# A change to a kernel

A Trainium2 kernel in raw Bass. Each change is traced through the code before it is run; then its result is given, and at the end why.

## The inputs

From the reference program:

~~~python
D_MODEL = 1024
BATCH = 1
SEQ = 128
DEPTH = 1
DEC_BATCH = 1
DEC_SEQ = 512
PAST_LEN = 256
GRID_W = 64
N_HEADS = 8
KV_HEADS = 2
Q_PER_KV = N_HEADS // KV_HEADS
HEAD_DIM = 64
ATTN_WIDTH = N_HEADS * HEAD_DIM
KV_WIDTH = KV_HEADS * HEAD_DIM
Q_BLOCK = 128
ROPE_THETA = 10000.0
ROPE_PAIRS = HEAD_DIM // 4
R_HEADS = 8
R_HEAD_DIM = 64
R_WIDTH = R_HEADS * R_HEAD_DIM
DECAY_RANK = 64
ICLR_RANK = 64
GATE_RANK = 128
R_IN_WIDTH = 3 * R_WIDTH + DECAY_RANK + ICLR_RANK + GATE_RANK
IN_WIDTH = ATTN_WIDTH + 2 * KV_WIDTH + R_IN_WIDTH + 2 * D_MODEL
D_FF = 2816
N_MOD = 6
NORM_EPS = 1e-6
GN_EPS = 64e-5
DECAY_OFFSET = 0.5
kernel_name = "hybrid_dit_attn_rwkv7_prefix_step"
~~~

The reference program's inputs, by name, type and shape:

~~~text
x_prompt: float32 [1, 128, 1024]
x_sample: float32 [1, 512, 1024]
cache_k: float32 [1, 1, 2, 256, 64]
cache_v: float32 [1, 1, 2, 256, 64]
state_rwkv: float32 [1, 1, 2, 8, 64, 64]
c: float32 [1, 1024]
c_ctx: float32 [1024]
w_ada: float32 [1, 1024, 6144]
b_ada: float32 [1, 6144]
norm1_g: float32 [1, 1024]
w_in: float32 [1, 1024, 4608]
q_norm_g: float32 [1, 64]
k_norm_g: float32 [1, 64]
rwkv_conv: float32 [1, 3, 1792]
rwkv_w0: float32 [1, 2, 512]
rwkv_w2: float32 [1, 2, 64, 512]
rwkv_a0: float32 [1, 2, 512]
rwkv_a2: float32 [1, 2, 64, 512]
rwkv_g2: float32 [1, 128, 512]
rwkv_k_k: float32 [1, 512]
rwkv_k_a: float32 [1, 512]
rwkv_r_k: float32 [1, 8, 64]
rwkv_ln_g: float32 [1, 512]
rwkv_ln_b: float32 [1, 512]
w_attn_br: float32 [1, 512, 1024]
w_rwkv_br: float32 [1, 512, 1024]
w_out: float32 [1, 1024, 1024]
norm2_g: float32 [1, 1024]
ffn_up: float32 [1, 1024, 5632]
ffn_conv: float32 [1, 3, 5632]
ffn_down: float32 [1, 2816, 1024]
final_norm_g: float32 [1024]
~~~

## The kernel

This version passes the check below. Parts that the changes do not touch are left out, as marked.

~~~python
from contextlib import ExitStack
import numpy as np
import concourse.bass as bass
from concourse import mybir
ALU = mybir.AluOpType
ACT = mybir.ActivationFunctionType
F32 = mybir.dt.float32
F32R = mybir.dt.float32r
I32 = mybir.dt.int32
AX = mybir.AxisListType.X
ds = bass.ds
P = 128
D = 1024
KD = D // P
T = 640
LAT, CTX = 512, 128
# ... lines 17 to 20 left out
NT = T // P
# ... lines 22 to 29 left out
LEVELS = (2, 4, 8, 16)
CH = 64
QK = 2 * 2 * 768 + 2 * 4 * LAT
QA = QK + 2 * P + 7 * 2 * 192
NC = T // CH
NG = 5
# ... lines 36 to 40 left out
    at, n = {}, 0
# ... lines 42 to 44 left out
        at[name] = n
        n += w
    return at, n
def const_columns():
    at, n = {}, 0
    for name, w in (("ident", P), ("sel", 2), ("blk", P), ("rot", P), ("i64", CH), ("mar", 4 * CH), ("near", 2 * CH),
                    ("lev", len(LEVELS) * 2 * CH), ("last", 2 * CH), ("reset", T), ("cos", LAT), ("sin", LAT),
                    ("heads", 8)):
        at[name] = n
        n += w
    return at, n
def constants():
    at, n = const_columns()
# ... lines 58 to 62 left out
    put("ident", (r == c) * 1.0)
# ... lines 64 to 73 left out
    put("i64", np.concatenate([np.eye(CH)] * 2))
    r, c = i[:, None] % CH, np.arange(CH)[None, :]
    put("mar", np.stack([np.stack([r < c, r <= c], 1), np.stack([r > c, r >= c], 1)], 1) * 1.0)
    put("near", np.stack([(r // 2 == c // 2) & (r < c), (r // 2 == c // 2) & (r > c)], 1) * 1.0)
    def half(a, m):
        return a % (2 * m) >= m
    lev = []
    for m in LEVELS:
        same = r // (2 * m) == c // (2 * m)
        lev.append(np.stack([same & half(r, m) & ~half(c, m), same & ~half(r, m) & half(c, m)], 1))
    put("lev", np.stack(lev, 1) * 1.0)
    put("last", np.stack([~half(r, 32) & half(c, 32), half(r, 32) & ~half(c, 32)], 1) * 1.0)
    put("reset", np.broadcast_to((np.arange(T) % CH != 0) * 1.0, (P, T)))
# ... lines 87 to 94 left out
class Steps:
# ... lines 96 to 103 left out
    def last(self, ins):
        self.need(self.do(ins))
    def enter(self, i, per):
        self.before, self.per = self.n + 0, per
# ... lines 108 to 112 left out
def build(nc, io):
# ... lines 114 to 128 left out
    def sb(name, shape, dt=F32):
        n = 4 * int(np.prod(shape[1:]))
        t = nc.alloc_sbuf_tensor_at(name, shape, dt, offset=spot[0])
        spot[0] += (n + 31) // 32 * 32
        assert spot[0] <= top, (name, spot[0])
        return t
    def sem(name):
        return ctx.enter_context(nc.semaphore(name))
    ps = ctx.enter_context(nc.psum_tensor("ps", [P, 8, 512], F32))
    psf = ps[:, :, :].rearrange("p b n -> p (b n)")
    def bank(b, n=512, off=0):
        return psf[:, b * 512 + off:b * 512 + off + n]
# ... lines 141 to 158 left out
    whi, wlo = zip(*[[sb(f"{name}{s}", [P, WEL], F32R) for name in ("whi", "wlo")] for s in range(2)])
# ... lines 160 to 188 left out
    def attention_inputs(at, name):
# ... lines 190 to 192 left out
        k, q0, q1, kc, v = (qa[:, a:b] for a, b in zip(edges, edges[1:]))
# ... lines 194 to 228 left out
    late_tb = spot[0]
    assert late_tb <= qa_at
    spot[0] = qa_at
    uc = [sb(f"uc{s}", [P, 3, T]) for s in range(2)]
    kt = [sb(f"kt{s}", [P, 2, T]) for s in range(2)]
    last_tb = spot[0]
    spot[0] += 4 * T
    bt = [sb(f"bt{s}", [P, 2, T]) for s in range(2)]
    ecs = [sb(f"ecs{s}", [P, 2, 3 * NC]) for s in range(2)]
    ex = [sb(f"ex{s}", [P, 2 * 3 * NC]) for s in range(2)]
    kfc = [sb(f"kfc{s}", [P, 2]) for s in range(2)]
    ar = [ar0, sb("ar1", [P, 2, NC, 2, CH])]
    hpw = [sb(f"hpw{s}", [P, 4 * P]) for s in range(2)]
# ... lines 242 to 247 stand in the diff
        out = []
        for j in range(9):
            if it:
                spot[0] = early_tb + 4 * T * j if j < 6 else last_tb if j == 8 else late_tb + (4 * ESIZE + 31) // 32 * 32 * (j - 6)
            elif j == 0:
                spot[0] = after_ring
            out.append(sb(f"tb{it}_{j}", [P, ESIZE if j in (6, 7) else T]))
            assert it or spot[0] <= norm_end
        return out
    tbs = [temporaries(it) for it in range(2)]
    spot[0] = ring_at
    akm, abm, bkt, rm = ([[], []] for _ in range(4))
    for g in (1, 0):
        for name, made in (("akm", akm), ("abm", abm), ("bkt", bkt)):
            for s in range(2):
                made[s].insert(0, sb(f"{name}{s}_{g}", [P, 2, 2, 2, CH]))
        if g:
            tm = [sb(f"tm{s}", [P, 2, 2, CH]) for s in range(2)]
# ... lines 266 to 277 stand in the diff
    spot[0] = ring_half
    ep = [[ysum[s][:, :, :].rearrange("p t n -> p (t n)")] + [sb(f"ep{s}_{j}", [P, T]) for j in range(1, 4)] for s in range(2)]
    spot[0] = qa_used_at
    bhi, blo = (sb(name, [P, 6, TP], F32R) for name in ("branch_hi", "branch_lo"))
    blo67 = [sb(f"branch_lo{k}", [P, TP], F32R) for k in (6, 7)]
    staged = [b[:, :].bitcast(F32) for b in blo67]
    gld_at = 8 * 18132
    assert spot[0] <= gld_at
    spot[0] = after_ring
    bhi67 = [sb(f"branch_hi{k}", [P, TP], F32R) for k in (6, 7)]
    bhi, blo = ([b[:, k, :] for k in range(6)] + [x[:, :] for x in more] for b, more in ((bhi, bhi67), (blo, blo67)))
    assert spot[0] <= after_ring + 2 * 2592
    spot[0] = gld_at
# ... lines 291 to 328 left out
    ident, sel, blk1, rotm = cc("ident"), cc("sel", 2), cc("blk"), cc("rot")
    i64 = cc("i64", CH)
    mar = cc("mar", 4 * CH).rearrange("p (d n) -> p d n", d=2)
    near = cc("near", 2 * CH).bitcast(I32).rearrange("p (d n) -> p d n", d=2)
    lev = cc("lev", len(LEVELS) * 2 * CH).bitcast(I32).rearrange("p (l d n) -> p l d n", l=len(LEVELS), d=2)
    last = cc("last", 2 * CH).bitcast(I32).rearrange("p (d n) -> p d n", d=2)
# ... lines 335 to 340 left out
        at = b * 512 + FLAT
# ... lines 342 to 346 left out
    def steps_of(ap, n=2):
        return ap.rearrange("p (d q n) -> p d q n", d=2, q=n)
# ... lines 349 to 377 left out
    rw_ld = [[sem(f"rwkv_loaded{it}_{s}") for s in range(2)] for it in range(2)]
# ... lines 379 to 381 left out
    pe_g = [sem(f"chunk_products{s}") for s in range(2)]
    dv_g = [sem(f"chunk_vector{s}") for s in range(2)]
    ac_g = [sem(f"chunk_scalar{s}") for s in range(2)]
    po_g = [sem(f"chunk_levels{s}") for s in range(2)]
# ... lines 386 to 409 left out
    LAGGED = ("P0", "U0", "S0", "Y0", "P1", "U1", "S1", "Y1")
    PE_ST = ["KB", "KA", "P0", "H1", "U0", "G1", "S0", "Y0", "H2", "G2", "P1", "H3", "U1", "G3", "S1", "Y1", "H4", "G4",
             "TR", "H5", "G5"]
    DV_ST = ["AB", "R0", "T0", "AK", "C1", "V1", "S0", "C2", "V2", "C3", "V3", "S1", "Y1", "C4", "V4", "V5"]
    AC_ST = ["P0", "H1", "U0", "H2", "P1", "H3", "U1", "Y1", "H4", "TR", "H5"]
    PO_ST = ["R0"]
    ADDED = (0, 3, 4)
    def in_order(names):
        for r in range(NG + 1):
            for name in names:
                g = r - (name in LAGGED)
                none = name == "S1" and g == NG - 1 or name == "Y1" and (
                    names is DV_ST and g not in ADDED or names is AC_ST and g in ADDED[1:])
                if 0 <= g < NG and not none:
# ... lines 424 to 427 left out
    for names in (PE_ST, DV_ST, AC_ST, PO_ST):
        COUNT[id(names)] = {stage: n + 1 for n, stage in enumerate(in_order(names))}
    def at_stage(names, it, g, name):
        count = COUNT[id(names)]
        return it * len(count) + count[g, name]
    def tile_of(g, d):
        return NT - 1 if g == 0 else g - 1 if d == 0 else NG - 1 - g
    def chunk_of(g, d, q):
        return 2 * tile_of(g, d) + (q if d == 0 else 1 - q)
# ... lines 437 to 439 left out
        at = 1024 * ((n + 1) % 3)
        return psf[:, at:at + 768]
    def place_of(g, d):
        return d if tile_of(g, 0) <= tile_of(g, 1) else 1 - d
    def columns_of(s, first, second, n=1):
        return ex[s][:, first:second + 1:second - first].unsqueeze(2).broadcast_to([P, 2, CH])
    @block.sync
    def _(sp):
# ... lines 448 to 470 left out
        for it in range(2):
            for s in range(2):
                sp.wait_ge(dv_g[s], at_stage(DV_ST, it, 0, "S1"))
# ... lines 474 to 526 left out
    def _(gp):
# ... lines 528 to 545 left out
        gp.dma_start(qa_s[:, QK:QA], qa_made[:, QK:QA]).then_inc(qa_st[1], 16)
        gp.wait_ge(kv_st, 32)
        gp.wait_ge(qa_st[0], 16)
        for s in range(2):
            gp.wait_ge(u_st[s], 16 * 6)
        gp.wait_ge(qa_st[1], 32)
        u_of = u_s.rearrange("(j h) p n -> h p j n", j=3)
        for s in range(2):
            gp.dma_start(hpw[s][:, :], hpw_d[s]).then_inc(rw_ld[0][s], 16)
            gp.dma_start(uc[s][:, :, :], u_of[s]).then_inc(rw_ld[0][s], 16)
        def presets(it, groups=range(NG)):
            for g, name, s in paired(PO_ST):
                if g not in groups:
                    continue
# ... lines 560 to 566 stand in the diff
                    gp.wait_ge(tile_done, 2 * BLK_BR)
                    presets(0, (0,))
                gp.wait_ge(tile_evac, 2 * i + s + 2 * (NBLK_U + NBLK_Q) + 3)
                gp.dma_start(gate_s[i, :, s, :], gout[s][:, :]).then_inc(g_st[s], 16)
        presets(0, range(1, NG))
        for s in range(2):
            gp.wait_ge(po_g[s], len(COUNT[id(PO_ST)]))
        for p in range(2):
            gp.memset(q2f[p][64:128], 0.0).then_inc(q2_zero, 1)
        gp.wait_ge(q2_zero, 2)
        for s in range(2):
            gp.wait_ge(g_st[s], 16 * NBLK_G)
        phase_over(gp, 2)
        phase_over(gp, 3)
# ... lines 581 to 590 left out
        gp.wait_ge(pe_g[0], at_stage(PE_ST, 1, NG - 1, "Y1"))
# ... lines 592 to 600 left out
    def _(pe):
        def dense_tile(s, j, ks, xh, xl, outs, width, stop=True):
            for n, k in enumerate(ks):
                hi = whi[s][:, k * width + j * P:k * width + j * P + P]
                lo = wlo[s][:, k * width + j * P:k * width + j * P + P]
                first, last = n == 0, n == len(ks) - 1
                for w, x in ((hi, xl[n]), (lo, xh[n]), (hi, xh[n])):
                    for o, v in zip(outs, halves(x)):
                        mm = pe.matmul(o, w, v, start=first, stop=last and w is hi and x is xh[n])
                    first = False
# ... lines 611 to 620 left out
        def dense_first(b, rows, xh, xl):
            pe.wait_ge(lo_done, b + 1)
            pe.wait_ge(hi_done, b + 1)
            for k in range(KD):
                pe.wait_ge(h_done, rows + k + 1)
                for j in range(2):
                    hi = whi[b % 2][:, k * 256 + j * P:k * 256 + j * P + P]
                    lo = wlo[b % 2][:, k * 256 + j * P:k * 256 + j * P + P]
                    for q, (w, x) in enumerate(((hi, xl[k]), (lo, xh[k]), (hi, xh[k]))):
                        for o, v in zip(out_halves(2 * j), halves(x)):
# ... lines 631 to 642 left out
        def square_sum(x, outs, first, last):
            for o, v in zip(outs, halves(x)):
                mm = pe.matmul(o, onesr[:, :].bitcast(F32), v, start=first, stop=last)
# ... lines 646 to 682 left out
        def turn_v():
            pe.wait_ge(arot_used, 5)
            for t in range(NT):
                src = qkv[:, 5, (L0 + t * P if t < 4 else C0):(L0 + t * P if t < 4 else C0) + P]
                mm = pe.transpose(bank(7 - t // 4, P, P * (t % 4)), src, ident)
# ... lines 688 to 695 left out
        def chunk_stage(it, g, name, s):
            b0, b1, b2, b3 = range(4 * s, 4 * s + 4)
            half = [slice(64 * h, 64 * h + 64) for h in range(2)]
            q = int(name[1]) if name in LAGGED else None
            def dv(n, gg=g):
                pe.wait_ge(dv_g[s], at_stage(DV_ST, it, gg, n))
            def ac(n, gg=g):
                pe.wait_ge(ac_g[s], at_stage(AC_ST, it, gg, n))
            def tokens(d, q):
                c = chunk_of(g, d, q)
                return slice(CH * c, CH * c + CH)
            def state(n):
                return smid[s] if g == 0 else si[s][(2 * g - 2 + n) % 2]
            first = g == 0 and q == 0
            if name in ("KB", "KA"):
# ... lines 711 to 716 left out
                b, src = (b1, bt[s]) if name == "KB" else (b0, kt[s])
                for d in range(2):
                    for q in range(2):
                        for r in half:
                            mm = pe.matmul(bank(b, P, P * (2 * d + q))[r], src[r, d, tokens(d, q)],
                                           ar[s][r, d, chunk_of(g, d, q), :, :].rearrange("p a n -> p (a n)"),
                                           start=True, stop=True)
            elif name == "TR":
                if g > 0:
                    dv("S1", g - 1)
                else:
                    ac_turned(it, s)
                for d in range(2):
# ... lines 730 to 756 stand in the diff
                    if g == 1:
                        pe.wait_ge(sl_done, it + 1)
                    elif g > 1:
# ... lines 760 to 780 stand in the diff
                    out = bank(b2, CH, 2 * P + CH * d)
                    if not first:
                        for r in half:
                            pe.matmul(out[r], ident[r, r], state(q)[r, d, :], start=True, stop=False)
                    for r in half:
                        pe.matmul(out[r], bkt[s][g % 2][r, d, q, 1, :], vt64[s][r, chunk_of(g, d, q), :], start=first, stop=False)
                    for r in half:
                        mm = pe.matmul(out[r], bkt[s][g % 2][r, d, q, 0, :], uw[s][r, d, :], start=False, stop=True)
            else:
                ac(f"U{q}")
                if q == 0 and g > 0:
                    if g - 1 in ADDED:
                        dv("Y1", g - 1)
                    else:
# ... lines 795 to 801 stand in the diff
                        mm = pe.matmul(out[r], uw[s][r, d, :], abm[s][g % 2][r, d, q, 1, :], start=False, stop=first)
                    if not first:
                        for r in half:
                            mm = pe.matmul(out[r], state(q)[r, d, :], ar[s][r, d, c, 1, :], start=False, stop=True)
            mm.then_inc(pe_g[s], 1)
        def ac_turned(it, s):
            pe.wait_ge(vt_turned[s], it + 1)
        def turn_values(it, s):
            for c in range(NC):
                for h in range(2):
                    r = slice(64 * h, 64 * h + 64)
                    mm = pe.matmul(bank(4 * s + 2 if it else 4 + 2 * s, CH, CH * c)[r], uc[s][r, 2, CH * c:CH * c + CH], ident[r, r], start=True,
                                   stop=True)
            mm.then_inc(pe_vt[s], 1)
        def chunks(it):
# ... lines 817 to 821 left out
            for g, name, s in paired(PE_ST):
# ... lines 823 to 825 left out
            for j in range(4):
                for s in range(2):
                    if j == 0:
                        pe.wait_ge(dv_g[s], at_stage(DV_ST, it, NG - 1, "Y1"))
# ... lines 830 to 849 left out
        def prepare_product(it, n):
# ... lines 851 to 855 left out
            else:
# ... lines 857 to 860 left out
                rows = slice(64 * low, 64 * low + 64)
# ... lines 862 to 889 left out
        def row_scores(n):
# ... lines 891 to 894 left out
            for keys in (slice(0, 512), slice(512, 768)):
# ... lines 896 to 899 left out
        def lse_turn(half, b):
            pe.wait_ge(lse_done, half + 1)
            for qt in range(4):
                mm = pe.matmul(bank(b, P, P * qt)[64:128], lse_cols[:, qt, :], ident, start=True, stop=True)
            mm.then_inc(lse_turned, 1)
        def context_rows():
            for j in range(4):
                for p in range(2):
                    rows = slice(64 * p, 64 * p + 64)
# ... lines 909 to 923 left out
        def context_scores():
            for p in range(2):
                pe.wait_ge(diag_done, 1 + p)
                pe.matmul(bank(6 + p), onesr[:, :].bitcast(F32), cdiag[p].rearrange("p t n -> p (t n)"), start=True, stop=False)
                rows = slice(64 * p, 64 * p + 64)
# ... lines 929 to 1006 left out
        def out_first():
# ... lines 1008 to 1010 left out
            for k in range(KD):
# ... lines 1012 to 1016 left out
                for q, (w, x) in enumerate(((hi, mlo[k]), (lo, mhi[k]), (hi, mhi[k]))):
                    for o, v in zip(out_halves(0), halves(x)):
# ... lines 1019 to 1049 left out
        def down_unit(n, s, k, again=False):
# ... lines 1051 to 1054 left out
            for f in (2, 3, 0, 1) if k == 0 and not again else range(4):
# ... lines 1056 to 1062 left out
                for q, (w, x) in enumerate(((hi, xl), (lo, xh), (hi, xh))):
                    for o, v in zip(outs, halves(x, TP - 2)):
# ... lines 1065 to 1082 left out
    def _(ac):
# ... lines 1084 to 1090 left out
        def x_rsqrt():
            ac.wait_ge(sq_used, KD)
            st.last(ac.activation(rs[:, :], tile(4), ACT.Ln, scale=1.0 / D, bias=EPS))
# ... lines 1094 to 1104 left out
        def modulate(n, scale, shift_at, hi):
            for k in range(KD):
# ... lines 1107 to 1114 left out
                ac.activation(hi[k][:, :], hf[k % 2][:, :], ACT.Copy).then_inc(hh_done, 1)
        def split_hi(b, s):
            ac.activation(whi[s][:, :], raw[s][:, :], ACT.Copy).then_inc(hi_done, 1)
# ... lines 1118 to 1124 left out
        def mod_row(n):
            ac.wait_ge(ada_done, n + 1)
            ac.activation(modrow[:, n * 512:n * 512 + 512], bank(2 + n % 2), ACT.Copy).then_inc(row_done, 1)
# ... lines 1128 to 1141 left out
        def conv_evac(n, j, wcol, fr, fa, conv_k):
# ... lines 1143 to 1145 left out
            ac.activation(fr[j][:, :], tile(2 * j), ACT.Copy)
# ... lines 1147 to 1151 left out
        def q_rsqrt(i):
# ... lines 1153 to 1155 left out
            st.last(ac.activation(arn[i % 2][:, :], psf[:, 2048:2048 + TP], ACT.Ln, scale=1.0 / 64, bias=EPS))
            ac.activation(arn[i % 2][:, :], arn[i % 2][:, :], ACT.Exp, scale=-0.5).then_inc(arn_done, 1)
        def v_turned():
            ac.wait_ge(vt_done, 1)
            for t in range(NT):
                dst = vo[:, t if t < 4 else 6, :, 64:128]
                ins = ac.activation(dst, bank(7 - t // 4, P, P * (t % 4)).rearrange("p (g n) -> p g n", g=2), ACT.Copy)
            ins.then_inc(vt_copied, 1)
        for k in range(6):
# ... lines 1165 to 1168 left out
            ac.activation(qkv[:, k, :], tile(2 * (k % 2)), ACT.Copy).then_inc(tile_evac, 1)
# ... lines 1170 to 1200 left out
        def prep_tanh(it, e, j):
# ... lines 1202 to 1206 left out
            dst, bias = ((tbs[it][3], hw0), (tbs[it][4], ha0))[j]
            ac.activation(dst[:, :], product_of(it, 2 + 2 * e + j), ACT.Tanh, scale=0.5,
# ... lines 1209 to 1223 left out
        def values_turned(it):
            for s in range(2):
                ac.wait_ge(pe_vt[s], it + 1)
                at = 4 * s + 2 if it else 4 + 2 * s
                ac.activation(vt64[s][:, :, :].rearrange("p t n -> p (t n)"), bank(at, T), ACT.Copy).then_inc(vt_turned[s], 1)
# ... lines 1229 to 1257 left out
        def attention_hi(k):
            ac.activation(bhi[k][:, L0:L0 + LAT], aout[:, k, :], ACT.Copy)
            ac.activation(bhi[k][:, C0:C0 + CTX], qc[:, k, :], ACT.Copy).then_inc(b_hi, 1)
        def rwkv_hi(k, of):
            ac.activation(bhi[k], of, ACT.Copy).then_inc(b_hi, 1)
        def between_stages(g, name):
# ... lines 1264 to 1267 left out
                else:
                    ac.wait_ge(b_ld[k - 4], 16)
                    rwkv_hi(k, staged[k - 4])
            if g == NG - 1 and name in ("U0", "U1"):
                q = int(name[1])
                if q == 0:
                    ac.wait_ge(w_ld[0], 8 * BLK_BR + 16)
                cols = slice(4 * P * 2 * q, 4 * P * 2 * q + 4 * P * 2)
                ac.activation(whi[0][:, cols], raw[0][:, cols], ACT.Copy).then_inc((half_hi, hi_done)[q], 1)
        def chunks(it):
            if it:
                values_turned(1)
            for g, name, s in paired(AC_ST):
# ... lines 1281 to 1297 stand in the diff
            for s in range(2):
                ac.wait_ge(dv_e[s], 3 * it + 1)
                ac.activation(ep[s][2][:, :], ep[s][1][:, :], ACT.Square).then_inc(ac_e[s], 1)
            ac.activation(scrap[:, :], onesr[:, 0:1].bitcast(F32), ACT.Ln)
            for s in range(2):
                at = (4 * s + 2) * 512
                ac.wait_ge(pe_e[s], 4 * it + 2)
                ac.activation(ep[s][2][:, :], psf[:, at:at + T], ACT.Ln, scale=1.0 / 64, bias=GN_EPS).then_inc(ln_done, 1)
            for s in range(2):
                ac.wait_ge(ln_done, 2 * it + s + 1)
                ac.activation(ep[s][2][:, :], ep[s][2][:, :], ACT.Exp, scale=-0.5).then_inc(ac_e[s], 1)
            for s in range(2):
                ac.wait_ge(rwo_done, 2 * it + s + 1)
# ... lines 1311 to 1334 left out
        def denominator_logs(half):
            ac.wait_ge(rexp_done, 16 * half + 16)
            ac.activation(lnd[:, 16 * half:16 * half + 16], den[:, 16 * half:16 * half + 16], ACT.Ln).then_inc(lnd_done, 1)
# ... lines 1338 to 1371 left out
        def ada_row(n):
            ac.wait_ge(ada_done, n + 1)
            ac.wait_ge(modt_done, n - 2)
            ac.activation(adrow[n % 2][:, :], bank(4), ACT.Copy).then_inc(row_done, 1)
        ac.wait_ge(w_ld[1], 8 * BLK_BR + 16)
        split_hi(BLK_BR + 1, 1)
        for f in range(KD):
# ... lines 1379 to 1383 left out
            ac.activation(mhi[f][:, :], m1[f % 2][:, :], ACT.Copy).then_inc(m_hi, 1)
# ... lines 1385 to 1394 left out
        st.last(ac.activation(rs[:, :], tile(6), ACT.Ln, scale=1.0 / D, bias=EPS))
# ... lines 1396 to 1398 left out
        def up_block(b, j0, s, first, split):
            for j in range(2):
                conv_evac(2 * b + j, j, pc("fconv", 6 * j0 + 3 * j + 1), fraw, facc, None if first else 2 * j0 + NU + j - 1)
# ... lines 1402 to 1410 left out
        def down_hi(n, s, k, first):
            ac.wait_ge(wd_ld[s], 8 * (n - s) + 16)
            if not first:
                ac.wait_ge(d_used, n - 1)
            second = first and s == 1
            ac.activation(whi[0][:, 512:1024] if second else whi[s][:, 0:512], raw[s][:, 0:512], ACT.Copy)
            ac.activation((dhi_second if second else dhi[s])[:, :], af[:, k, :], ACT.Copy).then_inc(d_hi, 1)
# ... lines 1418 to 1437 left out
        st.last(ac.activation(yrs[:, :], tile(0), ACT.Ln, scale=1.0 / D, bias=EPS))
        ac.activation(yrs[:, :], yrs[:, :], ACT.Exp, scale=-0.5).then_inc(rs_done, 1)
    @block.vector
    def _(dv):
        st = Steps(dv, dve)
        TT, STT, TS = dv.tensor_tensor, dv.scalar_tensor_tensor, dv.tensor_scalar
        def added_squares():
            for k in range(1, KD):
# ... lines 1446 to 1448 left out
                TT(rs[:, :], (sqf[0] if k == 1 else rs)[:, :], sqf[k % 2][:, :], ALU.add).then_inc(sqa_done, 1)
        def scaled(n, k, src):
            TT(xr[n][k % len(xr[n])][:, :], src[:, k, :], rs[:, :], ALU.mult).then_inc(xr_done, 1)
        def modulate(n, src, hi, lo, made):
            ahead = len(xr[n])
            for k in range(made, ahead):
                scaled(n, k, src)
            for k in range(KD):
                dv.wait_ge(hh_done, n * KD + k + 1)
                TT(lo[k][:, :], hf[k % 2][:, :], hi[k][:, :].bitcast(F32), ALU.subtract).then_inc(h_done, 1)
                if k + ahead < KD:
                    scaled(n, k + ahead, src)
        def next_lo(b, s):
            dv.wait_ge(hi_done, b + 1)
            TT(wlo[s][:, :], raw[s][:, :], whi[s][:, :].bitcast(F32), ALU.subtract).then_inc(lo_done, 1)
# ... lines 1464 to 1471 left out
        st.last(STT(sc, sc, 1.0, cin, ALU.add, ALU.mult))
# ... lines 1473 to 1476 left out
        TS(kac[:, 1, :], pc("ka", 0, 4), -0.5, 1.0, ALU.mult, ALU.add)
# ... lines 1478 to 1484 left out
        def mod_columns(at, n, b, off=0):
            return TT(modT[:, at:at + n, :], bank(b, 2 * n, off).rearrange("p (k c) -> p k c", c=2),
                      pc("bada", at, n).unsqueeze(2).broadcast_to([P, n, 2]), ALU.add)
        def one_plus(dst, at, g):
            return STT(dst[:, :, :], modT[:, at:at + KD, :], 1.0, pc(g, 0, KD).unsqueeze(2).broadcast_to([P, KD, 2]),
                       ALU.add, ALU.mult)
        dv.wait_ge(modt_done, ADA_EARLY - 1)
        st.last(mod_columns(0, 16, 6))
# ... lines 1493 to 1497 left out
        def convolve(n, j, taps, fr, fa, outs):
            dv.wait_ge(tile_evac, n + 3)
            st.last(STT(fa[j][:, 1:TP - 1], fr[j][:, 0:TP - 2], taps(0), fa[j][:, 1:TP - 1], ALU.mult, ALU.add))
            for a, w, o in outs:
                ins = STT(o, fr[j][:, a + 1:a + 1 + w], taps(2), fa[j][:, a:a + w], ALU.mult, ALU.add)
            ins.then_inc(conv_done, 1)
        def u_tile(n, t, dst, wait_stored):
# ... lines 1505 to 1507 left out
            convolve(n, j, lambda q: pc("rconv", 3 * t + q), craw, cacc,
                     ((L0, LAT, dst[:, 0:LAT]), (C0, CTX, dst[:, LAT:T])))
        def normed(i):
# ... lines 1511 to 1519 left out
            TT(rt1[:, :], qkv[:, j, L0:L0 + LAT], cosT, ALU.mult)
        def roped(i):
# ... lines 1522 to 1524 left out
            TT(rt2[:, :], bank(6), sinT, ALU.mult).then_inc(arot_used, 1)
            dv.wait_ge(arot_used, i + 1)
            if j < 4:
                TT(row, rt1[:, :], rt2[:, :], ALU.add).then_inc(aq_done, 1)
                dv.wait_ge(aq_done, i)
                for h in range(2):
                    half = qkv[64 * h:64 * h + 64, j, L0:L0 + LAT]
                    ins = dv.tensor_copy(qst[h][0:64, j, :], half)
                st.last(ins)
                for h in range(2):
                    half = qkv[64 * h:64 * h + 64, j, L0:L0 + LAT]
                    ins = TT(qst[h][64:128, j, :], half, qst[h][0:64, j, :].bitcast(F32), ALU.subtract)
                ins.then_inc(qst_done, 1)
            else:
                for kv in range(2):
                    rows = slice(64 * kv, 64 * kv + 64)
                    ins = TT(k2[:, kv, 0:LAT], rt1[rows, :], rt2[rows, :], ALU.add)
                dv.wait_ge(cache_ld, 48)
                st.last(ins)
                for h in range(2):
                    ins = dv.tensor_copy(kst[64 * h:64 * h + 64, 0], k2[:, :, :])
                st.last(ins)
                dv.memset(kst[64:128, 1].bitcast(F32), 1.0)
                TT(kst[0:64, 1], k2[:, :, :], kst[0:64, 0].bitcast(F32), ALU.subtract).then_inc(qst_done, 1)
# ... lines 1549 to 1562 left out
        def prepare(it):
# ... lines 1564 to 1566 left out
            for s in range(2):
# ... lines 1568 to 1575 left out
                for d in range(2):
                    dv.wait_ge(prep_read, 10 * it + 4 * s + 5 + 2 * d)
                    st.last(TS(lw[:, :], lw[:, :], -EHALF, -EHALF, ALU.mult, ALU.add))
                    st.last(dv.tensor_tensor_scan(ci[:, :], reset, lw[:, :], 0.0, ALU.mult, ALU.add))
# ... lines 1580 to 1584 left out
                    st.last(TT(e[:, NC:2 * NC], end, mid, ALU.subtract))
                    TT(e[:, 2 * NC:3 * NC - 1], e[:, NC:2 * NC - 1], e[:, 1:NC], ALU.add)
                    TT(cim[:, :, 1:CH + 1], by_chunk(ci[:, :]), mid.unsqueeze(2).broadcast_to([P, NC, CH]), ALU.subtract)\
# ... lines 1588 to 1590 left out
                    m_kd = st.do(TT(kd[:, :], tb[0][:, :], uk, ALU.mult))
# ... lines 1592 to 1595 left out
                    STT(tb[1][:, :], rate[:, :], 1.0, kk[:, :], ALU.add, ALU.mult).then_inc(b_made, 1)
                    st.need(m_kd)
                    if d == 1:
                        TT(ksum[s][:, :], ksum[s][:, :], kd[:, :], ALU.add)
                    yield
                    dv.wait_ge(ac_prep, 8 * it + 2 * s + 5 + d)
                    before, at = slice(0, CH), slice(1, CH + 1)
                    ea, er, eb = (up[:, :, before], up[:, :, at], cim[:, :, at]) if d == 0 else \
                        (cim[:, :, at], cim[:, :, before], up[:, :, before])
                    STT(ar[s][:, d, :, 0, :], by_chunk(kk[:, :]), -1.0, ea, ALU.mult, ALU.mult)
                    TT(ar[s][:, d, :, 1, :], by_chunk(uc[s][:, 0, :]), er, ALU.mult)
                    yield
                    dv.wait_ge(b_made, 4 * it + 2 * s + d + 1)
                    TT(by_chunk(kt[s][:, d, :]), by_chunk(kd[:, :]), eb, ALU.mult)
                    STT(by_chunk(bt[s][:, d, :]), by_chunk(tb[1][:, :]), 0.5, eb, ALU.mult, ALU.mult).then_inc(dv_prep, 1)
                    yield
        def chunk_stage(it, g, name, s):
# ... lines 1613 to 1618 stand in the diff
                dv.wait_ge(pe_g[s], at_stage(PE_ST, it, g, n))
            if name in ("AB", "AK"):
                b, dst = (b1, abm[s]) if name == "AB" else (b0, akm[s])
                product("KB" if name == "AB" else "KA")
                ins = TT(dst[g % 2][:, :, :, :, :].rearrange("p d q a n -> p d q (a n)"), steps_of(bank(b)),
# ... lines 1624 to 1641 stand in the diff
                n = 2 * g - 2 + q
                if g == 0:
                    dst, f = (smid[s], (28, 58)) if q == 0 else (stf[s], (19, 38))
                else:
                    dst, f = si[s][(n + 1) % 2], (20 + n, 56 - n)
                if g == 0 and q == 0 and it == 1:
                    dv.wait_ge(ns_st[s], 16)
                ins = TT(dst[:, :, :], bank(b2, P, 2 * P).rearrange("p (d n) -> p d n", d=2), columns_of(s, *f), ALU.mult)
            else:
                product("Y1")
# ... lines 1652 to 1662 stand in the diff
                dv.wait_ge(ex_done[s], 2 * it + 2)
                ins = TT(si[s][0][:, :, :], stv[s], columns_of(s, 0, 47), ALU.mult)
            ins.then_inc(sl_done, 1)
        def lows(k):
            dv.wait_ge(b_hi, k + 1)
            if k < 4:
                for at, of in ((slice(L0, L0 + LAT), aout[:, k, :]), (slice(C0, C0 + CTX), qc[:, k, :])):
                    ins = TT(blo[k][:, at], of, bhi[k][:, at].bitcast(F32), ALU.subtract)
            else:
                ins = TT(blo[k], staged[k - 4] if k < 6 else rwo[k - 6][:, :], bhi[k].bitcast(F32), ALU.subtract)
            ins.then_inc(b_lo, 1)
        def first_weights_lo(q):
            if q:
                dv.wait_ge(hi_done, BLK_BR + 1)
            else:
                dv.wait_ge(half_hi, 1)
            cols = slice(4 * P * 2 * q, 4 * P * 2 * q + 4 * P * 2)
            ins = TT(wlo[0][:, cols], raw[0][:, cols], whi[0][:, cols].bitcast(F32), ALU.subtract)
            if q:
                ins.then_inc(lo_done, 1)
        def between_stages(g, name):
            if name in ("V2", "V4") and 1 <= g <= 3:
                lows(2 * g - 2 + (name == "V4"))
            if g == NG - 1 and name == "S0":
                first_weights_lo(0)
        def epilogue(it):
            for s in range(2):
                at = 4 * s * 512
                dv.wait_ge(pe_e[s], 4 * it + 1)
                STT(ep[s][1][:, :], psf[:, at:at + T], -1.0 / 64, ep[s][0], ALU.mult, ALU.add).then_inc(dv_e[s], 1)
# ... lines 1693 to 1695 left out
            for s in range(2):
# ... lines 1697 to 1699 left out
                TT(ep[s][3][:, :], psf[:, at:at + T], uc[s][:, 2, :], ALU.mult).then_inc(dv_e[s], 1)
            if it:
                first_weights_lo(1)
            for s in range(2):
# ... lines 1704 to 1706 left out
                st.last(STT(y, y, pc("lng", 2 * it + s), ep[s][2][:, :], ALU.mult, ALU.mult))
                dv.wait_ge(dv_e[s], 3 * it + 3)
                st.last(STT(y, e3, pc("lnb", 2 * it + s), y, ALU.add, ALU.add))
                dv.wait_ge(pe_e[s], 4 * it + 4)
                for a, w, c in ((0, LAT, L0), (LAT, CTX, C0)):
                    ins = TT(rwo[s][:, c:c + w], psf[:, at + 1024 + a:at + 1024 + a + w], y[:, a:a + w], ALU.mult)
# ... lines 1713 to 1723 left out
        first = prepare(0)
        for t in range(2 * NBLK_G):
# ... lines 1726 to 1728 left out
            if t == 1:
                dv.wait_ge(low_done, 1)
                TS(gdT[:, :], gdT[:, :], 0.5, 0.5, ALU.mult, ALU.add)
            if 4 <= t < 12:
                for part in range((3 if t % 4 == 2 else 4) if t % 2 == 0 else 2):
                    next(first)
# ... lines 1735 to 1741 left out
        def lse_columns(half):
            at = slice(16 * half, 16 * half + 16)
            dv.wait_ge(lnd_done, half + 1)
            dv.wait_ge(max_done, 16 * half + 16)
            st.last(TT(nlse[:, at], nmax[:, at], lnd[:, at], ALU.subtract))
            st.last(dv.tensor_copy(lse_hi[:, at], nlse[:, at]))
            if half:
                dv.wait_ge(lse_turned, 1)
            by_tile = [x.rearrange("p (h t) -> p t h", t=4) for x in (lse_hi[:, at].bitcast(F32), nlse[:, at])]
            dv.tensor_copy(lse_cols[:, :, 4 * half:4 * half + 4], by_tile[0])
            TT(lse_cols[:, :, 8 + 4 * half:12 + 4 * half], by_tile[1], by_tile[0], ALU.subtract).then_inc(lse_done, 1)
# ... lines 1753 to 1770 left out
        def context_diagonals():
# ... lines 1772 to 1775 left out
            st.last(ins)
            for p in range(2):
                TT(cdiag[p], ident.unsqueeze(1).broadcast_to([P, 4, P]),
                   nmax[:, 32 + 4 * p:36 + 4 * p].unsqueeze(2).broadcast_to([P, 4, P]), ALU.mult).then_inc(diag_done, 1)
        def context_out():
            dv.wait_ge(rden_done, 4)
            TT(qc[:, :, :], bank(6).rearrange("p (k n) -> p k n", k=4), rden.rearrange("p (k n) -> p k n", k=4),
# ... lines 1783 to 1812 left out
        def merged_lo(f):
            dv.wait_ge(m_hi, f + 1)
            TT(mlo[f][:, :], m1[f % 2][:, :], mhi[f][:, :].bitcast(F32), ALU.subtract).then_inc(m_lo, 1)
        for f in range(KD):
# ... lines 1817 to 1821 left out
            STT(m1[j][:, :], gld[j][:, 0, :], 1.0, tile(4 * j), ALU.add, ALU.mult)
            STT(m2[j][:, :], gld[j][:, 1, :], 1.0, tile(4 * j + 2), ALU.add, ALU.mult).then_inc(tile_evac, 1)
            dv.wait_ge(tile_evac, 2 * BLK_BR + f + 3)
            TT(m1[j][:, :], m1[j][:, :], m2[j][:, :], ALU.add).then_inc(mf_done, 1)
# ... lines 1826 to 1832 left out
        st.last(mod_columns(16, 8, 6))
        st.last(TS(g1h[:, :, :], modT[:, 16:16 + KD, :], 0.5, None, ALU.mult))
        for o in range(KD):
            dv.wait_ge(tile_done, 2 * BLK_OUT + o + 1)
            for c, (a, w) in enumerate(((L0, LAT), (C0, CTX))):
                ins = STT(x1[:, o, a:a + w], tile(2 * (o % 2))[:, a:a + w], g1h[:, o, c:c + 1], x1[:, o, a:a + w],
                          ALU.mult, ALU.add)
# ... lines 1840 to 1845 left out
            if o == 6:
                dv.wait_ge(modt_done, 9)
                st.last(mod_columns(24, 16, 5, 16))
# ... lines 1849 to 1854 left out
        st.last(mod_columns(40, 8, 5, 48))
        TS(g2h[:, :, :], modT[:, 40:40 + KD, :], 0.5, None, ALU.mult)
        next_lo(BLK_UP + 1, 1)
        def up_block(b, j0, s, split):
            for j, dst in ((0, fcu), (1, fcg)):
                convolve(2 * b + j, j, lambda q, j=j: pc("fconv", 6 * j0 + 3 * j + q), fraw, facc, ((1, TP - 2, dst[:, :]),))
# ... lines 1861 to 1863 left out
            st.last(STT(fcg[:, :], ftg[:, :], 1.0, fcg[:, :], ALU.add, ALU.mult))
            TT(af[:, j0, :], fcg[:, :], fcu[:, :], ALU.mult).then_inc(act_done, 1)
# ... lines 1866 to 1872 left out
        def down_lo(n, s, k, second=False):
# ... lines 1874 to 1876 left out
            TT(wl, raw[s][:, 0:512], wh.bitcast(F32), ALU.subtract)
            TT(xl[:, :], af[:, k, :], xh[:, :].bitcast(F32), ALU.subtract).then_inc(d_lo, 1)
# ... lines 1879 to 1882 left out
        for g in range(2):
            if g:
                down_lo(FF + 1, 1, 1)
                dv.wait_ge(ysq_done, 4)
                for k in range(1, 4):
                    dv.wait_ge(yacc_done, k - 1)
                    TT(ysq[0][:, :], ysq[0][:, :], ysq[k][:, :], ALU.add).then_inc(yacc_done, 1)
# ... lines 1890 to 1895 left out
            for f in range(4):
                o = 4 * g + f
                for c, (a, w) in enumerate(((L0, LAT), (C0, CTX))):
                    ins = STT(x1[:, o, a:a + w], tile(2 * f)[:, a - 1:a - 1 + w], g2h[:, o, c:c + 1], x1[:, o, a:a + w],
                              ALU.mult, ALU.add)
# ... lines 1901 to 1915 left out
def lay_out(i):
# ... lines 1917 to 1937 left out
    state = i["state_rwkv"][0, l].reshape(2, 4, 2, 64, 64).transpose(1, 2, 4, 0, 3).reshape(4, P, P)
    return {
# ... lines 1940 to 1943 left out
        "hpw": np.ascontiguousarray(np.concatenate([wlow, g2w, state], 2)),
# ... lines 1945 to 1950 left out
def kernel(**inputs):
# ... lines 1952 to 1957 left out
    y, nk, nv, ns = (r.results[0][f"out_{k}"] for k, _ in OUTS)
    y = y.transpose(2, 0, 1).reshape(TP, D)
    heads = lambda a: a.reshape(2, 64, CTX).transpose(0, 2, 1)[None, None]
    state = ns.reshape(4, 2, 64, 2, 64).transpose(3, 0, 1, 4, 2).reshape(1, 1, 2, 8, 64, 64)
    return (np.ascontiguousarray(y[None, C0:C0 + CTX]), np.ascontiguousarray(y[None, L0:L0 + LAT]),
            np.ascontiguousarray(heads(nk)), np.ascontiguousarray(heads(nv)), np.ascontiguousarray(state))
~~~

## The check

Each version is built for the chip and then run in the instruction-level simulator with its race detector on. The run must end, and the outputs must be finite and agree with the reference within bounds. A version can fail by a data race, a semaphore race, a deadlock, NaN or inf, wrong values, a read of memory that it has not written, or a refusal by the build. The simulator fills memory that was never written with NaN and refuses most reads of bytes that still belong to an earlier tile.

## Change 1, to the kernel above

~~~diff
--- before.py
+++ after.py
@@ -242,6 +242,7 @@
     wcur = [w[:, 0:2 * P].rearrange("p (d n) -> p d n", d=2) for w in hpw]
     gcur = [w[:, 2 * P:3 * P] for w in hpw]
     stv = [w[:, 3 * P:4 * P].rearrange("p (d n) -> p d n", d=2) for w in hpw]
+    smid = [sb(f"smid{s}", [P, 2, CH]) for s in range(2)]
     assert spot[0] <= keep_u, (spot[0], keep_u)
     ESIZE = NC * (CH + 1)
     def temporaries(it):
@@ -266,12 +267,11 @@
             hm = [sb(f"hm{s}", [P, 2, 2, CH]) for s in range(2)]
             assert spot[0] == ring_half
     for s in range(2):
-        rm[s] += [sb(f"rm{s}_{g}", [P, 2, 2, CH]) for g in range(2)]
+        rm[s] += [sb(f"rm{s}_{g}", [P, 3, 2, CH]) for g in range(2)]
     vt64 = [sb(f"vt64_{s}", [P, NC, CH]) for s in range(2)]
     pw = [sb(f"pw{s}", [P, 2, CH]) for s in range(2)]
     uw = [sb(f"uw{s}", [P, 2, CH]) for s in range(2)]
     si = [[sb(f"si{s}_{n}", [P, 2, CH]) for n in range(2)] for s in range(2)]
-    smid = [sb(f"smid{s}", [P, 2, CH]) for s in range(2)]
     ysum = [sb(f"ysum{s}", [P, NT, P]) for s in range(2)]
     rwo = [sb(f"rwo{s}", [P, TP]) for s in range(2)]
     assert spot[0] <= qa_used_at, (spot[0], qa_used_at)
@@ -560,7 +560,7 @@
                 if g >= 2:
                     gp.wait_ge(pe_g[s], at_stage(PE_ST, it, g - 2, "U1"))
                 gp.tensor_copy(rm[s][g % 2][:, :, :, :].rearrange("p d q n -> p (d q) n"),
-                               i64.unsqueeze(1).broadcast_to([P, 4, CH])).then_inc(po_g[s], 1)
+                               i64.unsqueeze(1).broadcast_to([P, 6, CH])).then_inc(po_g[s], 1)
         for i in range(NBLK_G):
             for s in range(2):
                 if i == NBLK_G - 1 and s == 1:
@@ -730,27 +730,30 @@
                     for q in range(2):
                         for n, src in enumerate((bt[s], kt[s])):
                             for r in half:
-                                mm = pe.matmul(bank(b2, CH, CH * (4 * d + 2 * q + n))[r], src[r, d, tokens(d, q)], ident[r, r],
+                                mm = pe.matmul(bank(b3, CH, CH * (4 * d + 2 * q + n))[r], src[r, d, tokens(d, q)], ident[r, r],
                                                start=True, stop=True)
             elif name[0] == "H":
                 l = int(name[1])
-                dv("T0" if l == 1 else f"C{l - 1}")
-                for d in range(2):
-                    for q in range(2):
-                        for r in half:
-                            mm = pe.matmul(bank(b1, CH, CH * (2 * d + q))[r], abm[s][g % 2][r, d, q, 0, :], tm[s][r, d, q, :],
-                                           start=True, stop=True)
+                dv("AK" if l == 1 else f"C{l - 1}")
+                for q in range(2):
+                    for d in range(2):
+                        for r, away in zip(half, half[::-1]):
+                            mm = pe.matmul(bank(b0 + d, CH, CH * q)[away if d else r], abm[s][g % 2][r, d, q, 0, :],
+                                           tm[s][r, d, q, :], start=True, stop=True)
             elif name[0] == "G":
                 l = int(name[1])
                 ac(f"H{l}")
-                dv("AK" if l == 1 else f"V{l - 1}")
-                for d in range(2):
-                    for q in range(2):
-                        for r in half:
-                            left, right = rm[s][g % 2][r, d, q, :], hm[s][r, d, q, :]
+                if l > 1:
+                    dv(f"V{l - 1}")
+                for q in range(2):
+                    for d in range(2):
+                        for r, away in zip(half, half[::-1]):
+                            at = away if d else r
+                            turned, right = rm[s][g % 2][at, 2 * d, q, :], hm[s][at, d, q, :]
                             if l == 5:
-                                left, right = right, left
-                            mm = pe.matmul(bank(b0, CH, CH * (2 * d + q))[r], left, right, start=True, stop=True)
+                                mm = pe.matmul(bank(b0, CH, 4 * CH + CH * (2 * d + q))[at], right, turned, start=True, stop=True)
+                            else:
+                                mm = pe.matmul(bank(b0 + d, CH, 2 * CH + CH * q)[r], turned, right, start=True, stop=True)
             elif name[0] == "P":
                 if q == 0:
                     ac("TR")
@@ -760,21 +763,22 @@
                         dv("S1", g - 1)
                 else:
                     dv("S0")
-                for d in range(2):
-                    for r in half:
-                        mm = pe.matmul(bank(b2, CH, CH * d)[r], akm[s][g % 2][r, d, q, 0, :], vt64[s][r, chunk_of(g, d, q), :],
-                                       start=True, stop=first)
-                    if not first:
-                        for r in half:
-                            mm = pe.matmul(bank(b2, CH, CH * d)[r], ar[s][r, d, chunk_of(g, d, q), 0, :], state(q)[r, d, :],
-                                           start=False, stop=True)
+                for n in range(1 if first else 2):
+                    for d in range(2):
+                        for r, away in zip(half, half[::-1]):
+                            left, right = (ar[s][r, d, chunk_of(g, d, q), 0, :], state(q)[r, d, :]) if n else \
+                                (akm[s][g % 2][r, d, q, 0, :], vt64[s][r, chunk_of(g, d, q), :])
+                            mm = pe.matmul(bank(b2 + d, CH, 6 * CH)[away if d else r], left, right, start=n == 0,
+                                           stop=first or n == 1)
             elif name[0] == "U":
                 ac(f"P{q}")
                 if q == 0:
                     dv("V5")
                 for d in range(2):
-                    for r in half:
-                        mm = pe.matmul(bank(b2, CH, P + CH * d)[r], rm[s][g % 2][r, d, q, :], pw[s][r, d, :], start=True, stop=True)
+                    for r, away in zip(half, half[::-1]):
+                        at = away if d else r
+                        mm = pe.matmul(bank(b2 + d, CH, 7 * CH)[r], rm[s][g % 2][at, 2 * d, q, :], pw[s][at, d, :], start=True,
+                                       stop=True)
             elif name[0] == "S":
                 ac(f"U{q}")
                 for d in range(2):
@@ -795,7 +799,7 @@
                         ac("Y1", g - 1)
                 for d in range(2):
                     c = chunk_of(g, d, q)
-                    out = bank(b3, CH, P * place_of(g, d) + CH * (c % 2))
+                    out = bank(b2, CH, P * place_of(g, d) + CH * (c % 2))
                     for r in half:
                         pe.matmul(out[r], vt64[s][r, c, :], akm[s][g % 2][r, d, q, 1, :], start=True, stop=False)
                     for r in half:
@@ -1281,17 +1285,17 @@
                 b0, b1, b2, b3 = range(4 * s, 4 * s + 4)
                 ac.wait_ge(pe_g[s], at_stage(PE_ST, it, g, name))
                 if name[0] == "H":
-                    ins = ac.activation(hm[s][:, :, :, :].rearrange("p d q n -> p (d q n)"), bank(b1, 4 * CH), ACT.Copy)
+                    ins = ac.activation(hm[s][:, :, :, :].rearrange("p d q n -> p d (q n)"), ps[:, b0:b0 + 2, 0:2 * CH], ACT.Copy)
                 elif name[0] in "PU":
-                    dst, at = (pw[s], 0) if name[0] == "P" else (uw[s], P)
-                    ins = ac.activation(dst[:, :, :].rearrange("p d n -> p (d n)"), bank(b2, P, at), ACT.Copy)
+                    dst, at = (pw[s], 6 * CH) if name[0] == "P" else (uw[s], 7 * CH)
+                    ins = ac.activation(dst[:, :, :], ps[:, b2:b2 + 2, at:at + CH], ACT.Copy)
                 elif name == "TR":
-                    ins = ac.activation(bkt[s][g % 2][:, :, :, :, :].rearrange("p d q b n -> p (d q b n)"), bank(b2), ACT.Copy)
+                    ins = ac.activation(bkt[s][g % 2][:, :, :, :, :].rearrange("p d q b n -> p (d q b n)"), bank(b3), ACT.Copy)
                 elif g == 0:
-                    ins = ac.activation(ysum[s][:, NT - 1, :], bank(b3, P, P * place_of(g, 0)), ACT.Copy)
+                    ins = ac.activation(ysum[s][:, NT - 1, :], bank(b2, P, P * place_of(g, 0)), ACT.Copy)
                 else:
                     t0, t1 = sorted((tile_of(g, 0), tile_of(g, 1)))
-                    ins = ac.activation(ysum[s][:, t0:t1 + 1:t1 - t0, :], bank(b3, 2 * P).rearrange("p (d n) -> p d n", d=2), ACT.Copy)
+                    ins = ac.activation(ysum[s][:, t0:t1 + 1:t1 - t0, :], bank(b2, 2 * P).rearrange("p (d n) -> p d n", d=2), ACT.Copy)
                 ins.then_inc(ac_g[s], 1)
                 if it and s:
                     between_stages(g, name)
@@ -1613,6 +1617,7 @@
             b0, b1, b2, b3 = range(4 * s, 4 * s + 4)
             each = [P, 2, 2, CH]
             r1, t1 = rm[s][g % 2], tm[s]
+            half = [slice(64 * h, 64 * h + 64) for h in range(2)]
             def mine(n):
                 dv.wait_ge(dv_g[s], at_stage(DV_ST, it, g, n))
             def product(n):
@@ -1624,18 +1629,27 @@
                          mar.unsqueeze(2).broadcast_to([P, 2, 2, P]), ALU.mult)
             elif name == "R0":
                 dv.wait_ge(po_g[s], at_stage(PO_ST, it, g, "R0"))
-                ins = dv.copy_predicated(r1[:, :, :, :], near.unsqueeze(2).broadcast_to(each), steps_of(bank(b1))[:, :, :, 0:CH])
+                made = steps_of(bank(b1))[:, :, :, 0:CH]
+                ins = dv.copy_predicated(r1[:, 0:2, :, :], near.unsqueeze(2).broadcast_to(each), made)
+                for r, away in zip(half, half[::-1]):
+                    ins = dv.copy_predicated(r1[away, 2, :, :], near[r, 1].unsqueeze(1).broadcast_to([CH, 2, CH]), made[r, 1])
             elif name == "V5":
                 product("G5")
-                ins = dv.copy_predicated(r1[:, :, :, :], last.unsqueeze(2).broadcast_to(each), steps_of(bank(b0, 4 * CH)))
+                ins = dv.copy_predicated(r1[:, 0:3:2, :, :], last.unsqueeze(2).broadcast_to(each), steps_of(bank(b0, 4 * CH, 4 * CH)))
             elif name[0] == "C":
                 l = int(name[1])
                 product(f"G{l}")
-                ins = dv.copy_predicated(t1[:, :, :, :], lev[:, l - 1].unsqueeze(2).broadcast_to(each), steps_of(bank(b0, 4 * CH)))
+                ins = dv.copy_predicated(t1[:, :, :, :], lev[:, l - 1].unsqueeze(2).broadcast_to(each),
+                                         ps[:, b0:b0 + 2, 2 * CH:4 * CH].rearrange("p d (q n) -> p d q n", q=2))
             elif name == "T0" or name[0] == "V":
                 mine("R0" if name == "T0" else "C" + name[1])
-                src, dst = (r1, t1) if name == "T0" else (t1, r1)
-                ins = dv.transpose(dst[:, :, :, :].rearrange("p d q n -> p (d q n)"), src[:, :, :, :].rearrange("p d q n -> p (d q n)"))
+                if name == "T0":
+                    ins = dv.transpose(t1[:, :, :, :].rearrange("p d q n -> p (d q n)"),
+                                       r1[:, 0:2, :, :].rearrange("p d q n -> p (d q n)"))
+                else:
+                    for r, away in zip(half, half[::-1]):
+                        dv.transpose(r1[away, 2, :, :].rearrange("p q n -> p (q n)"), t1[r, 1, :, :].rearrange("p q n -> p (q n)"))
+                    ins = dv.transpose(r1[:, 0, :, :].rearrange("p q n -> p (q n)"), t1[:, 0, :, :].rearrange("p q n -> p (q n)"))
             elif name[0] == "S":
                 q = int(name[1])
                 product(name)
@@ -1652,11 +1666,11 @@
                 if g == 0:
                     dv.wait_ge(ac_g[s], at_stage(AC_ST, it, 0, "Y1"))
                     t = ysum[s][:, NT - 1, :]
-                    ins = TT(t, bank(b3, P, P * place_of(g, 1)), t, ALU.add)
+                    ins = TT(t, bank(b2, P, P * place_of(g, 1)), t, ALU.add)
                 else:
                     t0, t1 = sorted((tile_of(g, 0), tile_of(g, 1)))
                     t = ysum[s][:, t0:t1 + 1:t1 - t0, :]
-                    ins = TT(t, bank(b3, 2 * P).rearrange("p (d n) -> p d n", d=2), t, ALU.add)
+                    ins = TT(t, bank(b2, 2 * P).rearrange("p (d n) -> p d n", d=2), t, ALU.add)
             ins.then_inc(dv_g[s], 1)
         def first_states(it):
             for s in range(2):
~~~

### Trace

1. Hunks in order.
 - `smid` moves from the ring area to just after `hpw`.
 - `rm` grows from [P,2,2,CH] to [P,3,2,CH], and the preset copies 6 blocks of `i64` instead of 4.
 - TR moves from b2 to b3.
 - H writes b0+d columns 0:128, with its halves crossed for d=1.
 - G1 to G4 write b0+d columns 128:256, and G5 writes b0 columns 256:512.
 - P writes b2+d columns 384:448, and U writes b2+d columns 448:512.
 - Y moves from b3 to b2 columns 0:256. S stays in b2 columns 256:384.
 - The ScalarE and VectorE readers follow these places.
 - R0, V and V5 maintain a third `rm` slot that holds d=1 on the opposite half.
 - H1 waits AK instead of T0, and G1 drops its AK wait.

2. Space. Each `rm` tensor grows from 1024 to 1536 bytes, so four add 2048. The two `smid` tensors remove 2*512 = 1024 there and add 1024 before `keep_u`. The bases `qa_used_at` and `keep_u` are set in omitted lines, so neither total can be formed. `smid` is written at g=0 S0 before P1 reads it through `state(q)`, so the name has its writer. What else uses its new bytes in other phases is not printed.

3. Are the crossed halves consistent? Take d=1 and r=0:64. H contracts `abm[r]` with `tm[r]` and writes `[away]` of b1, so hm[64:128,1] holds that head. G uses `at = away`, reads `rm[at, 2]` and `hm[at, 1]`, and writes `[r]` of b1. C1 reads that back into tm[r,1]. G5 writes `[at]` at columns 256+64*(2+q), and V5 updates `r1[:, 0:3:2]`, so slot 2 on `away` receives its own head. P writes `[away]`, `pw` keeps that place, and U contracts `rm[at,2]` with `pw[at,1]` back into `[r]`. The values agree.

4. Is slot 2 filled before G1? The preset writes identity into all six blocks. R0 then copies `made[r, 1]` into `r1[away, 2]` for both halves. G1 follows `ac("H1")`, and H1 waited on AK, which comes after R0 and T0 in `DV_ST`. The dropped AK wait is therefore carried by H1. V1 rewrites slots 0 and 2 from `tm` after C1, which waited on G1. The masks depend on `i % CH`, so crossing halves leaves them valid.

5. Are the new VectorE operands legal? The R0 halves have one SBUF input (`near`) and one PSUM input (`made`), both starting at r, so the two-PSUM-input limit and the quadrant rule for SBUF pairs are not touched. `roped` already writes partitions 0:64 from 64:128. A shifted `dv.transpose` works on 32-row blocks from starts 0 and 64; the Trainium skill does not say a shift is refused. The fp32 writes go to SBUF.

6. Row tiles in one bank. H on b0 sends row half 0 to output half 0, and on b1 sends row half 0 to output half 1. G in b1 sends row half 1 to output half 0. Each bank and output half thus sees one row half through the H and G stages. P and U do the same in b3, while S and Y in b2 keep r to r. TR in b3 waits `dv("S1", g - 1)`, which lies behind ScalarE's U1 read.

7. Banks b0 and b1 between engines. H1 overwrites b0 after AK's read and b1 after R0's. G1 waits for ScalarE's H1 read. H2 waits C1. G5 waits `ac("H5")`, and H5 waited C4. The printed waits close every one of these pairs.

8. Bank b2 now carries P and U for d=0, S, and Y. TensorE's order is `... "U0", "G1", "S0", "Y0", "H2" ...`. For s=0, b2 is bank 2. In round 1 (g=0, q=0), S0 writes columns 256:384 and raises `pe_g[0]`. VectorE's S0 has `product(name)`, which passes at that value, and reads `bank(b2, P, 2 * P)` into `smid`. What holds Y0 back from bank 2 meanwhile?

9. Y0 waits `ac("U0")`, already met before S0 ran. Its `q == 0 and g > 0` branch is skipped at g=0, and for g>0 it waits only on Y1 of g-1. No `dv("S0")` stands there; that wait belongs to P1, after Y0, H2 and G2. The paired s=1 S0 in between waits on its own group's counters. So VectorE may be reading bank 2 columns 256:384 while TensorE writes bank 2 columns 0:256 in the same quadrants. In the earlier version Y0 wrote b3, so this pair lay in different banks.

10. Middle and last trips. At g=2, Y0 waits `ac("Y1", 1)`, which says nothing of VectorE's S0 of g=2. Y1 waits `ac("U1")`, and VectorE's S1 read of b2 may be open for g=0 to 3. At g=4 there is no VectorE S1, but S0 against Y0 remains. The column ranges are disjoint, so the numbers would agree if nothing collided. The Trainium skill's PSUM page says two engines may not touch one bank and quadrant at once, whatever the columns, and that the chip neither stalls nor arbitrates.

11. Could VectorE's Y1 read of b2 meet the next P0? For g=1, P0 comes after G5 of that round, whose `dv("V4")` lies behind Y1 of g=0 in `DV_ST`. ScalarE's Y1 precedes TR, which P0 waits on. This pair is ordered.

12. Weighing. The algebra, the slot updates and the dropped AK wait all close. Omitted lines leave the space totals and the reuse of `smid`'s bytes open. The one positive fault is moving Y into the bank from which VectorE still reads S: the PSUM access pair S0 and Y0 has no ordering, first at it=0, g=0. No cycle of waits appears. The forecast is a PSUM bank conflict, reported as a data race. The remaining doubt is whether same-bank accesses to disjoint columns are flagged by the check.

Verdict before the run: it fails with a data race (chance of passing: 25 in 100).

### Result

The version failed with a data race.

~~~text
PsumBankConflict: PSUM bank conflict (core 0): DVE READ(ps) and the earlier PE WRITE(ps) both use PSUM bank 2, partitions 0-31, and nothing orders them: the earlier instruction is PE instruction #2183 and engine DVE is only synchronized with PE instructions through #2170.
Prior Instruction I-3041 :  PE Matmult out=[dt.float32@ps_set+1216:[[4096, 64], [1, 64]]] in=[dt.float32@akm0_0_181_set+320:[[512, 64], [1, 64]], dt.float32@vt64_0_191_set+576:[[640, 64], [1, 64]]] start_tensor_calc=True stop_tensor_calc=False tile_size=(64, 64) tile_position=(0, 0) 
Current Instruction I-11108 : DVE TensorTensor wait:S[chunk_products0]>=20 out=[dt.float32@smid0_151_set:[[128, 128], [1, 128]]] in=[dt.float32@ps_set+1280:[[4096, 128], [1, 128]], dt.float32@ex0_144_set+28:[[60, 128], [30, 2], [0, 64]]] op=AluOpType.mult  update:S[chunk_vector0]++1
~~~

## Trying a fix

Step 9 names it: the PE write at `ps_set+1216` is Y0 for d=1, chunk 9, and the DVE read at `ps_set+1280`, gated by `chunk_products0>=20`, is S0. Step 10 names the Y1/S1 twin. Each Y must wait for VectorE's same-q S where that stage exists.

~~~diff
--- before.py
+++ after.py
@@ -793,4 +793,6 @@
             else:
                 ac(f"U{q}")
+                if q == 0 or g < NG - 1:
+                    dv(f"S{q}")
                 if q == 0 and g > 0:
                     if g - 1 in ADDED:
~~~

The wait puts every Y write behind VectorE's read of bank b2, and ScalarE's Y1 read behind VectorE's S1. VectorE reaches S0 needing only G1 and S0, and S1 needing only G3 and S1, all earlier in `PE_ST`, so no cycle appears. The guard avoids the missing count for S1 at g=4. A hidden fault in the reuse of `smid`'s bytes or in omitted waits remains possible, but less likely than a pass. Chance of passing: 84 in 100.

The patched version passed the check.

The run confirms that the added waits close the S0 conflict under the check; it was not run on a chip, and the S1 wait was not tested alone. The patch cures the fault, giving up Y's overlap with VectorE's S read. "needing only G1 and S0" is false, and so is its twin for S1: `product("KB" if name == "AB" else "KA")`, `po_g` and, at it=1, g=0, `ns_st` are waited on too, there or earlier in VectorE's queue. That these waits make no cycle is shown by the pass, not by that sentence.

## Why change 1 failed

The PSUM page of the Trainium skill gives the rule: two engines may not touch one bank and quadrant unordered, whatever the columns. Before the change Y wrote b3 while VectorE read S from b2, so no wait between them was needed.

A chip could be harmed whenever the two accesses overlap in time: the page measures a TensorE write against a VectorE read of one bank and quadrant as `PSUM_COLLISION`, with wrong reads, even at disjoint columns.

The trace in hindsight. The forecast was right. Step 9 decided it, and step 12 named the first case.

The result settles step 12's doubt: disjoint columns are flagged. The failing version reached the simulator, so its space assertions held, which settles step 2's space doubt. The possible reuse of `smid`'s bytes, on omitted lines, shows no fault in the patched version, which leaves them at the same place. Step 10's further pair, VectorE's S1 against Y1, was never reported by a run; the patched version orders it together with S0 against Y0. Step 9's placing of the other group's S0 rested on `paired`, which is not printed; the 13 matmuls from #2171 to #2183 support it: eight of that S0, four of Y0 for d=0, then the one reported.

To carry over. When a matmul output moves into a bank that another product already uses, list every other engine's read or write of that bank in the same quadrants, and find the wait, or chain of waits, that orders each against the new write; disjoint columns do not replace it.
